# A change to a kernel

A Trainium2 kernel in Tile. Each change is traced through the code before it is run; then its result is given, and at the end why.

## The inputs

From the reference program:

~~~python
D_MODEL = 1024
BATCH = 1
SEQ = 2048
DEPTH = 1
DEC_BATCH = 8
DEC_SEQ = 16
PAST_LEN = 256
CHUNK = 64
WINDOW = 128
N_WIN_CHUNKS = WINDOW // CHUNK
ATTN_WIDTH = D_MODEL // 2
N_HEADS = 8
HEAD_DIM = ATTN_WIDTH // N_HEADS
N_KV_HEADS = 2
GQA_GROUP = N_HEADS // N_KV_HEADS
Q_DIM = N_HEADS * HEAD_DIM
KV_DIM = N_KV_HEADS * HEAD_DIM
POOL_WIDTH = D_MODEL - ATTN_WIDTH
POOL_WINDOWS = (2, 4, 8, 16)
N_POOL_GROUPS = len(POOL_WINDOWS)
POOL_GROUP_DIM = POOL_WIDTH // N_POOL_GROUPS
POOL_HIST = max(POOL_WINDOWS) - 1
IN_PROJ_DIM = Q_DIM + 2 * KV_DIM + POOL_WIDTH
D_FF = 4 * D_MODEL
PLE_DIM = 256
RMS_EPS = 1e-6
kernel_name = "hymba_swa_sink_pool_stream_step"
_drawn_inputs = setup_inputs
def setup_inputs(seed: int = 0) -> dict:
    key = jax.random.key(seed)
    ks = jax.random.split(key, 24)
    f32 = jnp.float32
    def nrm(k, shape, scale=1.0):
        return jax.random.normal(k, shape, f32) * scale
    def gain(k, shape):
        return 1.0 + 0.05 * jax.random.normal(k, shape, f32)
    return {
        "x_prompt": nrm(ks[0], (BATCH, SEQ, D_MODEL)),
        "x_sample": nrm(ks[1], (DEC_BATCH, DEC_SEQ, D_MODEL)),
        "cache_k": nrm(ks[2], (DEPTH, DEC_BATCH, WINDOW, N_KV_HEADS, HEAD_DIM)),
        "cache_v": nrm(ks[3], (DEPTH, DEC_BATCH, WINDOW, N_KV_HEADS, HEAD_DIM)),
        "state_pool": nrm(ks[4], (DEPTH, DEC_BATCH, POOL_HIST, POOL_WIDTH)),
        "p_prompt": nrm(ks[5], (DEPTH, BATCH, SEQ, PLE_DIM)),
        "p_sample": nrm(ks[6], (DEPTH, DEC_BATCH, DEC_SEQ, PLE_DIM)),
        "ln_mix": gain(ks[7], (DEPTH, D_MODEL)),
        "w_in": nrm(ks[8], (DEPTH, D_MODEL, IN_PROJ_DIM), D_MODEL ** -0.5),
        "attn_sinks": nrm(ks[9], (DEPTH, N_HEADS), 0.5),
        "g_attn_out": gain(ks[10], (DEPTH, ATTN_WIDTH)),
        "w_pool": nrm(ks[11], (DEPTH, N_POOL_GROUPS, POOL_GROUP_DIM, POOL_GROUP_DIM), POOL_GROUP_DIM ** -0.5),
        "pool_scale": 0.5 + 0.05 * jax.random.normal(ks[12], (DEPTH, POOL_WIDTH), f32),
        "g_pool_out": gain(ks[13], (DEPTH, POOL_WIDTH)),
        "w_out": nrm(ks[14], (DEPTH, D_MODEL, D_MODEL), D_MODEL ** -0.5),
        "ln_ffn": gain(ks[15], (DEPTH, D_MODEL)),
        "w_up": nrm(ks[16], (DEPTH, D_MODEL, D_FF), D_MODEL ** -0.5),
        "w_down": nrm(ks[17], (DEPTH, D_FF, D_MODEL), D_FF ** -0.5),
        "ln_ple": gain(ks[18], (DEPTH, D_MODEL)),
        "w_ple_gate": nrm(ks[19], (DEPTH, D_MODEL, D_MODEL), D_MODEL ** -0.5),
        "w_ple_proj": nrm(ks[20], (DEPTH, PLE_DIM, D_MODEL), PLE_DIM ** -0.5),
        "ln_final": gain(ks[21], (D_MODEL,)),
    }
def setup_inputs(seed=0):
    import zlib
    import numpy as np
    out = dict(_drawn_inputs(seed))
    spreads = {}
    factors = {'attn_sinks': 8.0, 'ln_ple': 25.7}
    for name, (base, spread) in spreads.items():
        noise = np.random.default_rng([zlib.crc32(name.encode()), seed]).standard_normal(out[name].shape)
        drawn = base * np.exp(spread * noise) if base else spread * noise
        out[name] = __import__('jax').numpy.asarray(drawn.astype(out[name].dtype))
    for name, factor in factors.items():
        out[name] = (out[name] * factor).astype(out[name].dtype)
    return out
~~~

## The kernel

This version passes the check below. Parts that the changes do not touch are left out, as marked.

~~~python
from contextlib import ExitStack
import concourse.bass as bass
import concourse.tile as tile
from concourse import mybir
from concourse._compat import with_exitstack
F32 = mybir.dt.float32
F32R = mybir.dt.float32r
I32 = mybir.dt.int32
AF = mybir.ActivationFunctionType
ALU = mybir.AluOpType
AX = mybir.AxisListType
PSUM = bass.MemoryType.PSUM
DRAM = bass.MemoryType.DRAM
P = 128
D = 1024
KT = D // P
SEQ = 2048
NSTREAM = 8
TDEC = 16
NSAMP = NSTREAM * TDEC
NTOK = SEQ + NSAMP
BLOCKS = [256, 384, 384, 384, 384, 384]
STARTS = [sum(BLOCKS[:i]) for i in range(len(BLOCKS))]
SEQ_A = "I0 P1 M0 A0 K0 S0 I1 P2 M1 K1 I2 R0 A1 O0 P3 F0 R1 M2 K2 I3 A2 O1 R2 M3 F1 P4 K3 O2 A3 F2 P5 R3 I4 M4 O3 A4 F3 K4 I5 R4 M5 K5 A5 O4 F4 R5"
NXR = 4
TAGS = ("ms ms ms ms ms").split()
LOENG = [lambda nc: nc.vector]
ADENG = [lambda nc: nc.gpsimd]
QLENG = lambda nc: nc.vector
NQ1, NQ2 = 12, 13
NWR, NWL, NWH = 6, 5, 5
ROWS = {"xr": NXR, "sqa": 5, "sqt": 2, "rt": 2, "ot": 2}
NPR = [128] + BLOCKS[1:]
TILE0 = [sum(NPR[:i]) // P for i in range(len(NPR))]
CUTS = [256, 620, 984, 1348, 1712, 2072, 2432]
HALVES = []
for t0, t1 in zip(CUTS, CUTS[1:]):
    HALVES.append([])
    while t0 < t1:
        u = t0 % NTOK
        b = max(i for i in range(len(BLOCKS)) if STARTS[i] <= u)
        e = min(t1 - t0, STARTS[b] + BLOCKS[b] - u)
        HALVES[-1].append((b, u - STARTS[b], u - STARTS[b] + e))
        t0 += e
HN = [sum(c1 - c0 for _, c0, c1 in h) for h in HALVES]
HSTART = [sum(HN[:i]) for i in range(len(HN))]
HMAX = max(HN)
OPS = ("B11", "T2", "B21", "T1", "T3", "B22", "T4")
WOPS = ("A11", "S2", "A12", "S1", "S3", "S4", "A22")
NMAX = max(BLOCKS)
NQT = 4
NG = 4
HIST = 15
POOL_W = (2, 4, 8, 16)
WINDOW = 128
FT = 32
FCH = 4
NCH = FT // FCH
NPAIR = FT // 2
EPS = 1e-6
NEG = -1.0e30
NKEY = WINDOW + TDEC
C_GMIX, C_GFFN, C_GPLE, C_GFIN, C_GOUT = 0, 8, 16, 24, 32
C_PSC = 40
C_SINK = 44
C_SINKC = 52
C_W = 53
@with_exitstack
def hymba_step(ctx: ExitStack, tc: tile.TileContext, ins, outs):
    nc = tc.nc
    (xT, pT, ckT, cv, spT, w_in, w_out, w_up, w_down, w_gate, w_ple, w_pool, cvec, cshape) = ins
    (yT, k_out, v_out, pool_p_out, pool_s_out) = outs
    def xblk(t, k, b):
        o = STARTS[b] * k * P
        return t[o : o + P * k * BLOCKS[b]].rearrange("(p k n) -> p k n", p=P, k=k)
    const = ctx.enter_context(tc.tile_pool(name="const", bufs=1))
    wp = ctx.enter_context(tc.tile_pool(name="wp", bufs=3))
    quads = ctx.enter_context(tc.tile_pool(name="quads", bufs=NQ1))
    tmp = ctx.enter_context(tc.tile_pool(name="tmp", bufs=3))
    dram = ctx.enter_context(tc.tile_pool(name="dram", bufs=1, space=DRAM))
    pst = ctx.enter_context(tc.tile_pool(name="pst", bufs=2, space=PSUM))
    nc.scalar.preload_act_table_set("natural_log_exp_and_others")
    cv_sb = const.tile([P, C_W], F32, name="cv_sb")
    nc.sync.dma_start(out=cv_sb, in_=cvec)
    ones = const.tile([P, P], F32, name="ones")
    eps_t = const.tile([P, 1], F32, name="eps_t")
    nc.vector.memset(ones, 1.0)
    nc.vector.memset(eps_t, EPS)
    def half(t, k, h):
        o = HSTART[h] * k * P
        return t[o : o + P * k * HN[h]].rearrange("(p k n) -> p k n", p=P, k=k)
    rsd = [dram.tile([P, n], F32, name=f"rsd{b}") for b, n in enumerate(BLOCKS)]
    x1d = [dram.tile([P, KT, n], F32, name=f"x1d{b}") for b, n in enumerate(BLOCKS)]
    PS_BUFS = {"mm": 2, "sc": 2, "tr": 2, "pv": 1, "ms": 1}
    def ps_tile(tag, nm):
        return pst.tile([P, 512], F32, tag=tag, name=nm, bufs=PS_BUFS[tag])
    cnt = [0]
    dn_ring = [0]
    def ps_dn(nm):
        dn_ring[0] += 1
        return ps_tile(("mm", "mm", "pv")[dn_ring[0] % 3], nm)
    class WU:
        def __init__(self, units):
            self.units = units
        def hi(self, k):
            return self.units[k // 4][0][:, k % 4, :]
        def lo(self, k):
            return self.units[k // 4][1][:, k % 4, :]
    def load_u(src, eng=None):
        raw = wp.tile([P, 4, P], F32, tag="wr", name="wraw", bufs=NWR)
        nc.sync.dma_start(out=raw, in_=src)
        cnt[0] += 1
        return split_u(raw, eng or (nc.vector if cnt[0] % 2 else nc.gpsimd))
    def split_u(raw, eng):
        hi = wp.tile([P, 4, P], F32R, tag="wh", name="whi", bufs=NWH)
        lo = wp.tile([P, 4, P], F32R, tag="wl", name="wlo", bufs=NWL)
        split(raw, hi, lo, eng)
        return hi, lo
    def load_w(src, ktiles):
        return WU([load_u(src[:, k : k + 4, :]) for k in range(0, ktiles, 4)])
    def mm3(ps, whl, xs, first=True, last=True):
        n = len(xs)
        for i, (wk, (xh, xl)) in enumerate(xs):
            nc.tensor.matmul(ps, lhsT=whl.hi(wk), rhs=xh, start=first and i == 0, stop=False)
            nc.tensor.matmul(ps, lhsT=whl.lo(wk), rhs=xh, start=False, stop=False)
            nc.tensor.matmul(ps, lhsT=whl.hi(wk), rhs=xl, start=False, stop=last and i == n - 1)
    def ks(xt, N, kk):
        return [(k, (at8(xt[0], k)[:, :N], at8(xt[1], k)[:, :N])) for k in kk]
    def at8(qs, k):
        return qs[k // 4][:, k % 4, :]
    def split(src, hi, lo, lo_eng):
        nc.scalar.copy(out=hi, in_=src)
        lo_eng.tensor_tensor(out=lo, in0=src, in1=hi.bitcast(F32), op=ALU.subtract)
    class SumSq:
        def __init__(self, n, acc=None):
            self.n = n
            self.acc = acc if acc is not None else tmp.tile([P, NMAX], F32, tag="sqa", name="sqa", bufs=5)
            self.first = True
            self.last_sig = None
        def add(self, ap, c0=0, eng=nc.gpsimd, t=None):
            n = ap.shape[-1]
            o = self.acc[:, c0 : c0 + n]
            if self.first:
                self.last = nc.scalar.activation(out=o, in_=ap, func=AF.Square)
                self.first = False
            else:
                t = (t if t is not None else tmp.tile([P, NMAX], F32, tag="sqt", name="sqt", bufs=2))[:, :n]
                self.last = nc.scalar.activation(out=t, in_=ap, func=AF.Square)
                eng.tensor_tensor(out=o, in0=o, in1=t, op=ALU.add)
        def rstd_dve(self, dim, pstile):
# ... lines 151 to 153 left out
            y, u = (tmp.tile([P, NMAX], F32, tag="rt", name="rs_t", bufs=2)[:, :n] for _ in range(2))
            v = self.acc[:, :n]
            V = nc.vector
# ... lines 157 to 167 left out
        def rstd_load(self, dim, pstile):
            last = self.last_sig if self.last_sig is not None else self.last
            with tc.issue_after(last.ins if hasattr(last, "ins") else last):
                nc.scalar.preload_act_table_set("natural_log_exp_and_others")
            return self.rstd(dim, pstile)
        def rstd(self, dim, pstile):
            n = self.n
            ps = pstile[:, :n]
            nc.tensor.matmul(ps, lhsT=ones, rhs=self.acc[:, :n], start=True, stop=True)
            return self.rstd_ps(dim, ps)
        def rstd_ps(self, dim, ps):
            n = self.n
            u = self.acc[:, :n]
            y = tmp.tile([P, NMAX], F32, tag="rt", name="rs_t", bufs=2)[:, :n]
            nc.scalar.activation(out=u, in_=ps, func=AF.Ln, scale=1.0 / dim, bias=eps_t)
            nc.scalar.activation(out=y, in_=u, func=AF.Exp, scale=-0.5)
            nc.vector.scalar_tensor_tensor(out=u, in0=ps, scalar=EPS * dim, in1=y, op0=ALU.add, op1=ALU.mult)
            nc.vector.scalar_tensor_tensor(out=u, in0=u, scalar=-0.5 / dim, in1=y, op0=ALU.mult, op1=ALU.mult)
            nc.vector.scalar_tensor_tensor(out=u, in0=u, scalar=1.5, in1=y, op0=ALU.add, op1=ALU.mult)
            return u
    def gain_split(src, g, hi, lo, eng):
        c = cv_sb[:, g : g + 1]
        nc.scalar.activation(out=hi, in_=src, func=AF.Copy, scale=c)
        eng.scalar_tensor_tensor(out=lo, in0=src, scalar=c, in1=hi.bitcast(F32), op0=ALU.mult, op1=ALU.subtract)
    def row_tile(nm):
        return tmp.tile([P, NMAX], F32, tag="xr", name=nm, bufs=NXR)
    def load_norm(b, src, g, hl, rstd):
        N = BLOCKS[b]
        sq = SumSq(N)
        for k in range(KT):
            x = row_tile("x")[:, :N]
            nc.sync.dma_start(out=x, in_=src[:, k, :])
            gain_split(x, g + k, at8(hl[0], k)[:, :N], at8(hl[1], k)[:, :N], LOENG[k % len(LOENG)](nc))
            sq.add(x, eng=ADENG[k % len(ADENG)](nc))
        return rstd(sq)
    def hl_tile(nm):
        return tuple(
            [quads.tile([P, 4, NMAX], F32R, tag="q4", name=nm + c, bufs=NQ1) for _ in range(2)] for c in "hl"
        )
    state = {}
    nb = len(BLOCKS)
    def out_rstd(b):
        st_b = state[b]
        st_b["rb"] = st_b["sqb"].rstd(512, ps_tile(TAGS[3], "ps_ms"))
        st_b["ra"] = st_b["sqa"].rstd(512, ps_tile(TAGS[3], "ps_ms"))
    def out_proj(b, fill=()):
        N = BLOCKS[b]
        st_b = state[b]
        if "rb" not in st_b:
            out_rstd(b)
        rb, ra = st_b["rb"], st_b["ra"]
        sq = st_b["sq1"] = SumSq(N)
        for d in range(KT):
            whl = load_w(w_out[d], KT)
            xr = row_tile("xr")[:, :N]
            nc.sync.dma_start(out=xr, in_=xblk(xT, KT, b)[:, d, :])
            pb_ = ps_tile("mm", "ps_ob")[:, :N]
            mm3(pb_, whl, ks(st_b["mx"], N, range(4, 8)))
            pa_ = ps_tile("mm", "ps_oa")[:, :N]
            mm3(pa_, whl, ks(st_b["mx"], N, range(0, 4)))
            t = tmp.tile([P, NMAX], F32, tag="ot", name="ot", bufs=2)[:, :N]
            nc.vector.tensor_tensor(out=t, in0=pb_, in1=rb, op=ALU.mult)
            nc.gpsimd.tensor_tensor(out=xr, in0=xr, in1=t, op=ALU.add)
            t = tmp.tile([P, NMAX], F32, tag="ot", name="ot", bufs=2)[:, :N]
            nc.vector.tensor_tensor(out=t, in0=pa_, in1=ra, op=ALU.mult)
            nc.vector.tensor_tensor(out=xr, in0=xr, in1=t, op=ALU.add)
            nc.sync.dma_start(out=x1d[b][:, d, :], in_=xr)
            sq.add(xr, eng=nc.gpsimd)
            if d % 2 and fill:
                fill.pop(0)()
    def out_fin(b):
        rs = state[b]["sq1"].rstd(D, ps_tile("ms", "ps_ms"))
        nc.sync.dma_start(out=rsd[b], in_=rs)
    with tc.tile_pool(name="pa", bufs=2) as pa:
        mask = pa.tile([P, 256], F32, name="mask", bufs=1)
        ident = pa.tile([P, P], F32, name="ident", bufs=1)
        invc = pa.tile([P, NG, 16], F32, name="invc", bufs=1)
        pgain = pa.tile([P, NG], F32, name="pgain", bufs=1)
        nsink = pa.tile([P, 9], F32, name="nsink", bufs=1)
        wpool_h = pa.tile([P, NG, P], F32R, name="wpool_h", bufs=1)
        wpool_l = pa.tile([P, NG, P], F32R, name="wpool_l", bufs=1)
        NVP = 7
        vph = [pa.tile([P, 192], F32R, name=f"vph{i}", bufs=1) for i in range(NVP)]
        vpl = [pa.tile([P, 192], F32R, name=f"vpl{i}", bufs=1) for i in range(NVP)]
        ext = pa.tile([P, NG, HIST + NMAX], F32, name="ext", bufs=1)
        smp_v = pa.tile([P, NSAMP], F32, name="smp_v", bufs=1)
        def consts():
            nc.sync.dma_start(out=mask, in_=cshape[:, 0:256])
            nc.sync.dma_start(out=ident, in_=cshape[:, 256:384])
            nc.sync.dma_start(out=invc, in_=cshape[:, 384:448].rearrange("p (g j) -> p g j", g=NG))
            wpool_raw = pa.tile([P, NG, P], F32, tag="at", name="wpool_raw", bufs=3)
            nc.sync.dma_start(out=wpool_raw, in_=w_pool)
            split(wpool_raw, wpool_h, wpool_l, nc.gpsimd)
            nc.vector.tensor_scalar(
                out=nsink, in0=cv_sb[:, C_SINK : C_SINK + 9], scalar1=-1.0, scalar2=None, op0=ALU.mult
            )
            nc.vector.tensor_tensor(
                out=pgain, in0=cv_sb[:, C_PSC : C_PSC + NG], in1=cv_sb[:, C_GOUT + 4 : C_GOUT + 8], op=ALU.mult
            )
            for t in vph + vpl:
                nc.gpsimd.memset(t[:, 64:128].bitcast(F32), 0.0)
            nc.gpsimd.memset(ext[:, :, 0:HIST], 0.0)
        def pool_mix(b, L):
            st_b = state[b]
            mh, ml = st_b["mx"]
            for g, w in enumerate(POOL_W):
# ... lines 274 to 276 left out
                while step < w:
                    nxt = pa.tile([P, HIST + NMAX], F32, tag="pt", name="pt", bufs=2)
# ... lines 279 to 287 left out
                dt = pa.tile([P, HIST + NMAX], F32, tag="pt", name="dt", bufs=2)[:, :L]
# ... lines 289 to 297 left out
                t = pa.tile([P, HIST + NMAX], F32, tag="pt", name="sqb", bufs=2)[:, :L] if g else o
# ... lines 299 to 305 left out
        def pool_mix4(b, src, S, L, col):
            W = HIST + L
            w2 = [
                pa.tile([P, NQT, 256], F32, tag="pm", name="pw").rearrange("p a k -> p (a k)")[
# ... lines 310 to 323 left out
            dt = pa.tile([P, NQT, P], F32, tag="at", name="dt4", bufs=3)
            for g, w in enumerate(POOL_W):
# ... lines 326 to 329 left out
                if S == 1:
                    h16 = pa.tile([P, 16], F32, tag="h16", name="h16", bufs=1)
# ... lines 332 to 341 left out
            bt = pa.tile([P, NQT, P], F32, tag="at", name="bt4", bufs=3)
# ... lines 343 to 345 left out
        def put_a(b, po, c, st_b_sq=None, g0=0):
# ... lines 347 to 349 left out
            t = pa.tile([P, NQT, P], F32, tag="at", name="at", bufs=3)
# ... lines 351 to 354 left out
            a = pa.tile([P, NQT, P], F32, tag="at", name="ag", bufs=3)
# ... lines 356 to 358 left out
        def attn_tile(b, i):
# ... lines 360 to 365 left out
            J = (1,) if first else (0, 1)
            c0 = 128 if first else 0
            nk = 256 - c0
            st = pa.tile([P, 4, 8], F32, tag="st", name="st")
            rmax, negm, den, esk = (st[:, j, :] for j in range(4))
            pt = []
            for kv in range(2):
                r = slice(kv * 64, kv * 64 + 64)
                pm = pa.tile([P, NQT, 256], F32, tag="pm", name="pm")
# ... lines 375 to 416 left out
            for kv in range(2):
                for j in J:
# ... lines 419 to 421 left out
                    ph = pa.tile([P, NQT, P], F32R, tag="ph", name="ph")
                    pl = pa.tile([P, NQT, P], F32R, tag="pl", name="pl")
# ... lines 424 to 431 left out
        def attn_sample(b, c):
            st_b = state[b]
            qh, ql = st_b["q"]
            kh, kl = st_b["k"]
            rm = pa.tile([P, 4, NSTREAM], F32, tag="st", name="rm")
            sv = nsink[:, 8:9]
            asm = pa.tile([P, NQT, P], F32, tag="at", name="asm", bufs=3)
            for s in range(NSTREAM):
                ps = ps_tile("sc", "ps_ssc")
                o = ps[:, :NKEY]
                buf = pa.tile([P, NQT, P], F32, tag="at", name="sbuf", bufs=3).rearrange("p t q -> p (t q)")
                qbd, cvs, kc = buf[:, 0:P], buf[:, P : 2 * P], buf[:, 2 * P : 2 * P + NKEY]
                new = slice(s * TDEC, (s + 1) * TDEC)
                nc.sync.dma_start(out=kc[:, 0:WINDOW], in_=ckT[:, s, :])
                nc.sync.dma_start(out=cvs, in_=cv[:, s, :])
                nc.vector.memset(qbd, 0.0)
                for kv in range(2):
                    r = slice(kv * 64, kv * 64 + 64)
                    qn = (r, slice(None), slice(c + s * TDEC, c + (s + 1) * TDEC))
                    nc.vector.tensor_tensor(
                        out=qbd[r, kv * 64 : kv * 64 + 64].rearrange("p (t q) -> p t q", t=NQT),
                        in0=qh[qn].bitcast(F32), in1=ql[qn].bitcast(F32), op=ALU.add,
                    )
                kn = (slice(None), slice(WINDOW + c + s * TDEC, WINDOW + c + (s + 1) * TDEC))
                nc.vector.tensor_tensor(
                    out=kc[:, WINDOW:NKEY], in0=kh[kn].bitcast(F32), in1=kl[kn].bitcast(F32), op=ALU.add
                )
                nc.tensor.matmul(o, lhsT=qbd, rhs=kc, start=True, stop=True)
                mx, ng, dn, ek = (rm[:, i, s : s + 1] for i in range(4))
                nc.vector.tensor_reduce(out=mx, in_=o, axis=AX.X, op=ALU.max)
                nc.vector.tensor_scalar(out=ng, in0=mx, scalar1=-0.125, scalar2=sv, op0=ALU.mult, op1=ALU.min)
                nc.vector.tensor_tensor(out=ek, in0=ng, in1=sv, op=ALU.subtract)
                nc.scalar.activation(out=ek, in_=ek, func=AF.Exp)
                pm, ptc = kc, qbd
                ptn = buf[0:TDEC, 2 * P : 4 * P].rearrange("p (a q) -> p a q", a=2)
                nc.scalar.activation(out=pm, in_=o, func=AF.Exp, scale=0.125, bias=ng, accum_out=dn)
                nc.vector.tensor_tensor(out=dn, in0=dn, in1=ek, op=ALU.add)
                nc.vector.reciprocal(out=dn, in_=dn)
                nc.vector.tensor_scalar(out=pm, in0=pm, scalar1=dn, scalar2=None, op0=ALU.mult)
                tp = ps_tile("tr", "ps_str").rearrange("p (t q) -> p t q", t=NQT)
                nc.tensor.transpose(tp[:, 0, :], pm[:, 0:128], ident)
                nc.tensor.transpose(tp[0:TDEC, 1, :], pm[:, 128:NKEY], ident)
                nc.tensor.transpose(tp[0:TDEC, 2, :], smp_v[:, new], ident)
                nc.scalar.copy(out=ptc, in_=tp[:, 0, :])
                nc.vector.tensor_copy(out=ptn, in_=tp[0:TDEC, 1:3, :])
                oo = tp[:, 3, :]
                nc.tensor.matmul(oo, lhsT=cvs, rhs=ptc, start=True, stop=False)
                nc.tensor.matmul(oo, lhsT=ptn[:, 1, :], rhs=ptn[:, 0, :], start=False, stop=True)
                for kv in range(2):
                    r = slice(kv * 64, kv * 64 + 64)
                    nc.scalar.copy(
                        out=asm[r, :, s * TDEC : (s + 1) * TDEC],
                        in_=oo[r, kv * 64 : kv * 64 + 64].rearrange("p (t q) -> p t q", t=NQT),
                    )
            put_a(b, asm, c)
        def prologue0():
            N = BLOCKS[0]
            xh, xl = hl_tile("xn")
            src = xblk(xT, KT, 0)
            w0 = []
            ps = ps_tile("ms", "ps_ms")[:, :N]
            sq = SumSq(N)
            xt = [pa.tile([P, NQT, 256], F32, tag="pm", name="x0").rearrange("p a k -> p (a k)") for _ in range(2)]
            xt += [pa.tile([P, NQT, P], F32, tag="at", name="x0", bufs=3).rearrange("p a k -> p (a k)") for _ in range(2)]
            xt = [xt[i // 2][:, i % 2 * N : i % 2 * N + N] for i in range(4)] + [t[:, :N] for t in xt[2:]]
            for k in range(KT):
                x = xt[k] if k < len(xt) else row_tile("x0")[:, :N]
                nc.sync.dma_start(out=x, in_=src[:, k, :])
                if k < 2:
                    w0.append(load_u(w_in[0][:, 4 * k : 4 * k + 4, :], eng=nc.vector))
                gain_split(x, C_GMIX + k, at8(xh, k)[:, :N], at8(xl, k)[:, :N], nc.vector)
                if k % 2:
                    nc.scalar.activation(out=x, in_=x, func=AF.Square)
                else:
                    nc.gpsimd.tensor_tensor(out=x, in0=x, in1=x, op=ALU.mult)
                nc.tensor.matmul(ps, lhsT=ones, rhs=x, start=k == 0, stop=k == KT - 1)
            state[0] = {"xn": (xh, xl), "w0": WU(w0), "rs": sq.rstd_ps(D, ps)}
        def prologue(b):
            xn = hl_tile("xn")
            rs = load_norm(b, xblk(xT, KT, b), C_GMIX, xn, lambda sq: sq.rstd(D, ps_tile(TAGS[4], "ps_ms")))
            state[b] = {"xn": xn, "rs": rs}
        def in_proj(b):
            N = BLOCKS[b]
            samp, last = b == 0, b == nb - 1
            NP = NPR[b]
            st_b = state[b]
            kh = pa.tile([P, WINDOW + NMAX], F32R, tag="kh", name="kh")
            kl = pa.tile([P, WINDOW + NMAX], F32R, tag="kl", name="kl")
            qh = pa.tile([P, NQT, NMAX], F32R, tag="qh", name="qh")
            ql = pa.tile([P, NQT, NMAX], F32R, tag="ql", name="ql")
            st_b["q"], st_b["k"] = (qh, ql), (kh, kl)
            if b:
                pn = NPR[b - 1]
                for a, o in zip((kh, kl), state[b - 1]["k"]):
                    nc.gpsimd.tensor_copy(out=a[:, 0:WINDOW], in_=o[:, pn : pn + WINDOW].bitcast(F32))
                nc.gpsimd.tensor_copy(out=ext[:, :, 0:HIST], in_=ext[:, :, pn : pn + HIST])
            if samp:
                o = HIST + NP
                exs = ext[:, :, o : o + NSTREAM * (HIST + TDEC)].rearrange("p g (s l) -> p g s l", s=NSTREAM)
                for g in range(NG):
                    nc.sync.dma_start(out=exs[:, g, :, 0:HIST], in_=spT[:, g])
                st_b["exs"] = exs
            for e in range(10):
                rs = st_b["rs"]
                whl = st_b["w0"] if b == 0 and e == 0 else load_w(w_in[e], KT)
                ps = ps_tile("mm", "ps_in")[:, :N]
                mm3(ps, whl, ks(st_b["xn"], N, range(KT)))
                if e == 1 or e >= 6:
                    z = None
                else:
                    z = tmp.tile([P, NMAX], F32, tag="ot", name="z", bufs=2)[:, :N]
                    nc.vector.tensor_tensor(out=z, in0=ps, in1=rs, op=ALU.mult)
                if e == 0:
                    split(z, kh[:, WINDOW : WINDOW + N], kl[:, WINDOW : WINDOW + N], nc.vector)
                    if samp:
                        nc.sync.dma_start(out=k_out[:, WINDOW:], in_=z[:, NP:N])
                    if last:
                        nc.sync.dma_start(out=k_out[:, 0:WINDOW], in_=z[:, NP - WINDOW : NP])
                elif e == 1:
                    vT = row_tile("vT")
                    nc.vector.tensor_tensor(out=vT[:, :N], in0=ps, in1=rs, op=ALU.mult)
                    if samp:
                        nc.gpsimd.tensor_copy(out=smp_v, in_=vT[:, NP:N])
                        nc.sync.dma_start(out=v_out[:, WINDOW:], in_=vT[:, NP:N])
                    if last:
                        nc.sync.dma_start(out=v_out[:, 0:WINDOW], in_=vT[:, NP - WINDOW : NP])
                    for i in range(NP // P):
                        gt = TILE0[b] + i
                        tp = ps_tile(TAGS[0], "ps_vt")[:, :P]
                        nc.tensor.transpose(tp, vT[:, i * P : (i + 1) * P], ident)
                        sp = lambda t: t.rearrange("p (a c) -> p a c", c=64)[:, 0:3:2, :]
                        split(
                            tp.rearrange("p (a c) -> p a c", c=64), sp(vph[gt % NVP]), sp(vpl[gt % NVP]), nc.vector
# ... lines 565 to 568 left out
                else:
# ... lines 570 to 573 left out
                    if samp:
                        nc.vector.tensor_tensor(
                            out=exs[:, g, :, HIST : HIST + TDEC],
                            in0=ps[:, NP:N].rearrange("p (s q) -> p s q", s=NSTREAM),
                            in1=rs[:, NP:N].rearrange("p (s q) -> p s q", s=NSTREAM),
                            op=ALU.mult,
                        )
        def mixers(b):
            N = BLOCKS[b]
            st_b = state[b]
            st_b["mx"] = hl_tile("mx")
            st_b["sqb"] = SumSq(N)
            st_b["sqa"] = SumSq(N)
        def attn(b):
            for i in range(NPR[b] // P):
                attn_tile(b, i)
        def pool(b):
            if b:
                pool_mix(b, NPR[b])
            else:
                pool_mix4(b, state[b]["exs"], NSTREAM, TDEC, P)
                for g in range(NG):
                    nc.sync.dma_start(out=pool_s_out[:, g], in_=state[b]["exs"][:, g, :, TDEC : TDEC + HIST])
                pool_mix4(b, ext[:, :, : HIST + P].rearrange("p g (s l) -> p g s l", s=1), 1, P, 0)
            if b == nb - 1:
                nc.sync.dma_start(out=pool_p_out, in_=ext[:, :, NPR[b] : NPR[b] + HIST])
        acts = {
            "P": prologue, "I": in_proj, "M": mixers, "A": attn, "K": pool, "S": lambda b: attn_sample(b, NPR[b]),
            "R": out_rstd, "O": out_proj, "F": out_fin,
        }
        prologue0()
        consts()
        for step in SEQ_A.split():
            acts[step[0]](int(step[1]))
    with tc.tile_pool(name="pb", bufs=2) as pb:
        Q1, Q2 = 0, 1
        free = [NQ1, NQ2]
        pool_of = {}
        def take(nm, prefer=Q2):
            p = prefer if free[prefer] else 1 - prefer
            assert free[p], nm
            free[p] -= 1
            if p == Q1:
                t = quads.tile([P, 4, NMAX], F32R, tag="q4", name=nm, bufs=NQ1)
            else:
                t = pb.tile([P, 4, HMAX], F32R, tag="q4b", name=nm, bufs=NQ2)
            pool_of[id(t)] = (p, t)
            return t
        def drop(*ts):
            for t in ts:
                free[pool_of.pop(id(t))[0]] += 1
        def row(tag, nm, n, dt=F32):
            return tmp.tile([P, NMAX], dt, tag=tag, name=nm, bufs=ROWS[tag])[:, :n]
        def pieces(h):
            o = 0
            for b, c0, c1 in HALVES[h]:
                yield b, slice(c0, c1), slice(o, o + c1 - c0)
                o += c1 - c0
        ops, acc, hq, x2, sqs = {}, {}, {}, {}, {}
        up_ring = [0]
        free[Q1] -= 4
        def comb_begin(s):
            ops[s] = {o: (take(o + "h"), take(o + "l")) for o in OPS}
            n = HN[2 * s]
            rs = [row("sqa", "rs1", n) for _ in range(2)]
            for i in range(2):
                for b, c, o in pieces(2 * s + i):
                    nc.sync.dma_start(out=rs[i][:, o], in_=rsd[b][:, c])
            return rs
        def comb(s, rs, k):
            n = HN[2 * s]
            r = {}
            for kk in range(2):
                for i in range(2):
                    x = r[kk, i] = row("xr", "xc", n)
                    kt = k + 4 * kk
                    for b, c, o in pieces(2 * s + i):
                        nc.sync.dma_start(out=x[:, o], in_=x1d[b][:, kt, c])
                    nc.vector.scalar_tensor_tensor(
                        out=x, in0=x, scalar=cv_sb[:, C_GFFN + kt : C_GFFN + kt + 1], in1=rs[i],
                        op0=ALU.mult, op1=ALU.mult,
                    )
            def put(o, x):
                h, l = ops[s][o]
                split(x, h[:, k, :n], l[:, k, :n], nc.vector)
            def sub(x, a, b):
                nc.gpsimd.tensor_tensor(out=x, in0=a, in1=b, op=ALU.subtract)
            b11, b12, b21, b22 = r[0, 0], r[0, 1], r[1, 0], r[1, 1]
            put("B11", b11)
            sub(b11, b12, b11)
            put("T1", b11)
            put("B22", b22)
            sub(b12, b22, b12)
            put("T3", b12)
            sub(b22, b22, b11)
            put("T2", b22)
            put("B21", b21)
            sub(b21, b21, b22)
            put("T4", b21)
        def comb_steps(s):
            box = []
            return [lambda: box.append(comb_begin(s)) or comb(s, box[0], 0)] + [
                lambda k=k: comb(s, box[0], k) for k in range(1, 4)
            ]
        def up(s, p):
            n = HN[2 * s]
            raw_u = lambda nm: wp.tile([P, 4, P], F32, tag="wr", name=nm, bufs=NWR)
            sum_u = lambda nm: pb.tile([P, 4, P], F32, tag="ws", name=nm, bufs=3)
            raw = {}
            for nm, f, k0 in (("A11", 2 * p, 0), ("A21", 2 * p + 1, 0), ("A22", 2 * p + 1, 4), ("A12", 2 * p, 4)):
                raw[nm] = raw_u(nm)
                nc.sync.dma_start(out=raw[nm], in_=w_up[f][:, k0 : k0 + 4, :])
            def wsum(o, a, b, op):
                nc.gpsimd.tensor_tensor(out=raw[o], in0=raw[a], in1=raw[b], op=op)
            raw["S1"], raw["S2"] = sum_u("S1"), sum_u("S2")
            wsum("S1", "A21", "A22", ALU.add)
            wsum("S2", "S1", "A11", ALU.subtract)
            wt = {"A11": split_u(raw["A11"], nc.vector), "S2": split_u(raw["S2"], nc.vector)}
            raw["S3"] = raw["A21"]
            wsum("S3", "A11", "A21", ALU.subtract)
            raw["S4"] = sum_u("S4")
            wsum("S4", "A12", "S2", ALU.subtract)
            for nm, eng in zip(WOPS[2:], (nc.gpsimd, nc.vector, nc.vector, nc.vector, nc.gpsimd)):
                wt[nm] = split_u(raw[nm], eng)
            def prod(w, o):
                up_ring[0] += 1
                ps = ps_tile(("sc", "tr")[up_ring[0] % 2], "ps_up")[:, :n]
                xh, xl = ops[s][o]
                mm3(ps, WU([wt[w]]), [(k, (xh[:, k, :n], xl[:, k, :n])) for k in range(4)])
                return ps
            hh, hl = hq[s, p] = take("hh"), take("hl")
            def hidden(x, i):
                nc.vector.scalar_tensor_tensor(out=x, in0=x, scalar=0.0, in1=x, op0=ALU.max, op1=ALU.mult)
                split(x, hh[:, i, :n], hl[:, i, :n], nc.vector)
            def add(o, a, b):
                nc.vector.tensor_tensor(out=o, in0=a, in1=b, op=ALU.add)
            x11 = row("rt", "x11", n)
            nc.scalar.copy(out=x11, in_=prod("A11", "B11"))
            u = row("ot", "u", n)
            add(u, prod("S2", "T2"), x11)
            add(x11, prod("A12", "B21"), x11)
            hidden(x11, 0)
            v = row("sqt", "v", n)
            add(v, prod("S1", "T1"), u)
            p7 = prod("S3", "T3")
            add(u, p7, u)
            x22 = row("rt", "x22", n)
            add(x22, p7, v)
            hidden(x22, 3)
            add(v, prod("S4", "B22"), v)
            hidden(v, 1)
            add(u, prod("A22", "T4"), u)
            hidden(u, 2)
            if p == NPAIR - 1:
                drop(*[t for o in OPS for t in ops[s][o]])
        def down_unit(c, d):
            return load_u(w_down[c * (KT // 2) + d // 2][:, 4 * (d % 2) : 4 * (d % 2) + 4, :])
        def down_one(s, c, d, h, wu):
            n = HN[h]
            i = h - 2 * s
            ps = ps_dn("ps_dn")[:, :n]
            xs = []
            for j in range(4):
                hh, hl = hq[s, 2 * c + j // 2]
                xs.append((j, (hh[:, 2 * (j % 2) + i, :n], hl[:, 2 * (j % 2) + i, :n])))
            mm3(ps, wu, xs)
            a = acc[h][d // 4][:, d % 4, :n].bitcast(F32)
            nc.vector.tensor_tensor(out=a, in0=ps, in1=a, op=ALU.add)
            return a
        def acc_load(s):
            for h in (2 * s, 2 * s + 1):
                acc[h] = [take("acc", Q1) for _ in range(2)]
                for i in range(2):
                    for b, c, o in pieces(h):
                        nc.sync.dma_start(
                            out=acc[h][i][:, :, o].bitcast(F32), in_=x1d[b][:, 4 * i : 4 * i + 4, c]
                        )
        def down(s, c):
            for d in range(KT):
                wu = WU([down_unit(c, d)])
                for h in (2 * s, 2 * s + 1):
                    down_one(s, c, d, h, wu)
            drop(*hq[s, 2 * c], *hq[s, 2 * c + 1])
        def down_last(s, fill):
            c = NPAIR // 2 - 1
            for h in (2 * s, 2 * s + 1):
                n = HN[h]
                if h % 2:
                    drop(*[t for q in x2[h - 1] for t in q])
                else:
                    drop(*hq[s, 2 * c], *hq[s, 2 * c + 1])
                x2[h] = [(take("x2h"), take("x2l")) for _ in range(2)]
                sq = sqs[h] = SumSq(n)
                for d in range(KT):
                    a = down_one(s, c, d, h, WU([down_unit(c, d)]))
                    xh, xl = x2[h][d // 4]
                    gain_split(a, C_GPLE + d, xh[:, d % 4, :n], xl[:, d % 4, :n], nc.vector)
                    sq.add(a, eng=nc.gpsimd)
                    if d % 2 and fill:
                        fill.pop(0)()
        def tail(s, h):
            n = HN[h]
            rs = sqs[h].rstd_load(D, ps_tile("ms", "ps_ms"))
            pt = []
            for k in range(2):
                l, hi, r = row("xr", "ptl", n, F32R), row("xr", "pth", n, F32R), row("rt", "ptr", n)
                nc.sync.dma_start(out=r, in_=half(pT, 2, h)[:, k, :])
                split(r, hi, l, nc.gpsimd)
                pt.append((hi, l))
            sq = sqs[h] = SumSq(n)
            very_last = h == len(HALVES) - 1
            xs = [(k, (x2[h][k // 4][0][:, k % 4, :n], x2[h][k // 4][1][:, k % 4, :n])) for k in range(KT)]
            for d in range(KT):
                if d % 2 == 0:
                    wpl = WU([load_u(w_ple[d // 2], eng=nc.gpsimd)])
                whl = WU([load_u(w_gate[d][:, 4 * i : 4 * i + 4, :], eng=nc.gpsimd) for i in range(2)])
                pe = ps_dn("ps_ple")[:, :n]
                mm3(pe, wpl, [(2 * (d % 2) + k, pt[k]) for k in range(2)])
                ps = ps_dn("ps_gt")[:, :n]
                mm3(ps, whl, xs)
                sg = row("ot", "sg", n)
                nc.vector.tensor_tensor(out=sg, in0=ps, in1=rs, op=ALU.mult)
                sq.last_sig = nc.scalar.activation(out=sg, in_=sg, func=AF.Sigmoid)
                nc.vector.tensor_tensor(out=sg, in0=pe, in1=sg, op=ALU.mult)
                a = acc[h][d // 4][:, d % 4, :n].bitcast(F32)
                nc.vector.tensor_tensor(out=a, in0=a, in1=sg, op=ALU.add)
                sq.add(a, eng=nc.vector)
                if very_last:
                    nc.scalar.activation(out=a, in_=a, func=AF.Copy, scale=cv_sb[:, C_GFIN + d : C_GFIN + d + 1])
            if h % 2:
                drop(*[t for q in x2[h] for t in q])
        def finish(h):
            n = HN[h]
            very_last = h == len(HALVES) - 1
            if very_last:
                rs = sqs[h].rstd_load(D, ps_tile("ms", "ps_ms"))
            else:
                rs = sqs[h].rstd_dve(D, ps_tile("ms", "ps_ms"))
            for k in range(KT):
                q = acc[h][k // 4].bitcast(F32)
                a = q[:, k % 4, :n]
                if very_last:
                    (nc.gpsimd if k in (3, 7) else nc.vector).tensor_tensor(out=a, in0=a, in1=rs, op=ALU.mult)
                else:
                    nc.vector.scalar_tensor_tensor(
                        out=a, in0=a, scalar=cv_sb[:, C_GFIN + k : C_GFIN + k + 1], in1=rs,
                        op0=ALU.mult, op1=ALU.mult,
                    )
                if k % 2:
                    (nc.scalar if very_last and k % 4 == 3 else nc.sync).dma_start(
                        out=half(yT, KT, h)[:, k - 1 : k + 1, :], in_=q[:, k % 4 - 1 : k % 4 + 1, :n]
                    )
            drop(*acc[h])
        st = comb_steps(0)
        out_proj(5, st)
        for f in st:
            f()
        out_fin(5)
        free[Q1] += 4
        for s in range(3):
            last = s == 2
            if s == 0:
                up(s, 0)
                up(s, 1)
            else:
                up(s, 0)
                finish(2 * s - 2)
                tail(s - 1, 2 * s - 1)
                up(s, 1)
                finish(2 * s - 1)
            up(s, 2)
            acc_load(s)
            for c in range(NPAIR // 2 - 1):
                down(s, c)
                up(s, 2 * c + 3)
                if 2 * c + 4 < NPAIR:
                    up(s, 2 * c + 4)
            fill = [] if last else comb_steps(s + 1)
            down_last(s, fill)
            for f in fill:
                f()
            tail(s, 2 * s)
            if last:
                finish(2 * s)
                tail(s, 2 * s + 1)
                finish(2 * s + 1)
def _prep(i):
    import numpy as np
    c = np.ascontiguousarray
    def blocked(full, k):
        full = full.reshape(NTOK, k, P)
        return np.concatenate(
            [full[s : s + n].transpose(2, 1, 0).reshape(-1) for s, n in zip(STARTS, BLOCKS)]
        )
    def halved(full, k):
        full = np.concatenate([full, full]).reshape(2 * NTOK, k, P)
        return np.concatenate([full[a:e].transpose(2, 1, 0).reshape(-1) for a, e in zip(CUTS, CUTS[1:])])
    def stripes(w):
        kk, e = w.shape
        return c(w.reshape(kk // P, P, e // P, P).transpose(2, 1, 0, 3))
    def cols(v):
        return v.reshape(-1, P).T
    def tokens(prompt, sample):
        return np.concatenate([prompt[: NPR[0]], sample.reshape(NSAMP, -1), prompt[NPR[0] :]])
# ... lines 878 to 881 left out
    )
    w_in = i["w_in"][0]
    w_in = np.concatenate([w_in[:, 512:640], w_in[:, 640:768], w_in[:, :512][:, qperm], w_in[:, 768:]], axis=1)
    w_out = i["w_out"][0]
    w_out = np.concatenate([w_out[:512][qperm], w_out[512:]], axis=0)
# ... lines 887 to 926 left out
_OUTS = [
# ... lines 928 to 933 left out
def build(nc, shapes):
    ins = [nc.dram_tensor("in_" + n, s, F32, kind="ExternalInput").ap() for n, s in shapes]
    outs = [nc.dram_tensor("out_" + n, s, F32, kind="ExternalOutput").ap() for n, s in _OUTS]
    with tile.TileContext(nc, schedule_with_timeline_sim=True) as tc:
        hymba_step(tc, ins, outs)
# ... lines 939 to 951 left out
    def kvo(a):
        a = np.ascontiguousarray(a.T)
        return a[:P].reshape(1, 1, WINDOW, 2, 64), a[P:].reshape(1, NSTREAM, TDEC, 2, 64)
# ... lines 955 to 967 left out
~~~

## The check

Each version is built for the chip and then run in the instruction-level simulator with its race detector on. The run must end, and the outputs must be finite and agree with the reference within bounds. A version can fail by a data race, a semaphore race, a deadlock, NaN or inf, wrong values, a read of memory that it has not written, or a refusal by the build. The simulator fills memory that was never written with NaN and refuses most reads of bytes that still belong to an earlier tile. Tile gives a tile its slot at its first write; tiles of one tag take their slots in the order in which the code first writes them, while other ready work may be reordered; a deadlock over slots is found when the kernel is built.

## Change 1, to the kernel above

~~~diff
--- before.py
+++ after.py
@@ -21,18 +21,18 @@
 NTOK = SEQ + NSAMP
 BLOCKS = [256, 384, 384, 384, 384, 384]
 STARTS = [sum(BLOCKS[:i]) for i in range(len(BLOCKS))]
-SEQ_A = "I0 P1 M0 A0 K0 S0 I1 P2 M1 K1 I2 R0 A1 O0 P3 F0 R1 M2 K2 I3 A2 O1 R2 M3 F1 P4 K3 O2 A3 F2 P5 R3 I4 M4 O3 A4 F3 K4 I5 R4 M5 K5 A5 O4 F4 R5"
+SEQ_A = "I0 P1 M0 A0 K0 S0 I1 P2 M1 K1 I2 R0 A1 O0 P3 F0 R1 M2 K2 I3 A2 O1 R2 M3 F1 P4 K3 O2 A3 F2 P5 R3 I4 C0 M4 O3 A4 C1 F3 K4 I5 C2 R4 M5 K5 C3 A5 O4 F4 R5"
 NXR = 4
 TAGS = ("ms ms ms ms ms").split()
 LOENG = [lambda nc: nc.vector]
 ADENG = [lambda nc: nc.gpsimd]
 QLENG = lambda nc: nc.vector
-NQ1, NQ2 = 12, 13
+NQ1, NQ2 = 12, 12
 NWR, NWL, NWH = 6, 5, 5
 ROWS = {"xr": NXR, "sqa": 5, "sqt": 2, "rt": 2, "ot": 2}
 NPR = [128] + BLOCKS[1:]
 TILE0 = [sum(NPR[:i]) // P for i in range(len(NPR))]
-CUTS = [256, 620, 984, 1348, 1712, 2072, 2432]
+CUTS = [256, 624, 992, 1360, 1728, 2080, 2432]
 HALVES = []
 for t0, t1 in zip(CUTS, CUTS[1:]):
     HALVES.append([])
@@ -116,8 +116,26 @@
         lo = wp.tile([P, 4, P], F32R, tag="wl", name="wlo", bufs=NWL)
         split(raw, hi, lo, eng)
         return hi, lo
-    def load_w(src, ktiles):
-        return WU([load_u(src[:, k : k + 4, :]) for k in range(0, ktiles, 4)])
+    saved = {}
+    def load_w(src, ktiles, key, b):
+        if key in saved:
+            units = []
+            for dh, dl in saved[key]:
+                hi = wp.tile([P, 4, P], F32R, tag="wh", name="whi", bufs=NWH)
+                lo = wp.tile([P, 4, P], F32R, tag="wl", name="wlo", bufs=NWL)
+                nc.sync.dma_start(out=hi.bitcast(F32), in_=dh)
+                nc.sync.dma_start(out=lo.bitcast(F32), in_=dl)
+                units.append((hi, lo))
+            return WU(units)
+        units = [load_u(src[:, k : k + 4, :]) for k in range(0, ktiles, 4)]
+        if b == 1:
+            saved[key] = []
+            for i, (hi, lo) in enumerate(units):
+                dh, dl = (dram.tile([P, 4, P], F32, name=f"ws{key}{i}{c}") for c in "hl")
+                nc.sync.dma_start(out=dh, in_=hi.bitcast(F32))
+                nc.sync.dma_start(out=dl, in_=lo.bitcast(F32))
+                saved[key].append((dh, dl))
+        return WU(units)
     def mm3(ps, whl, xs, first=True, last=True):
         n = len(xs)
         for i, (wk, (xh, xl)) in enumerate(xs):
@@ -218,7 +236,7 @@
         rb, ra = st_b["rb"], st_b["ra"]
         sq = st_b["sq1"] = SumSq(N)
         for d in range(KT):
-            whl = load_w(w_out[d], KT)
+            whl = load_w(w_out[d], KT, f"o{d}", b)
             xr = row_tile("xr")[:, :N]
             nc.sync.dma_start(out=xr, in_=xblk(xT, KT, b)[:, d, :])
             pb_ = ps_tile("mm", "ps_ob")[:, :N]
@@ -235,6 +253,58 @@
             sq.add(xr, eng=nc.gpsimd)
             if d % 2 and fill:
                 fill.pop(0)()
+    def row(tag, nm, n, dt=F32):
+        return tmp.tile([P, NMAX], dt, tag=tag, name=nm, bufs=ROWS[tag])[:, :n]
+    def pieces(h):
+        o = 0
+        for b, c0, c1 in HALVES[h]:
+            yield b, slice(c0, c1), slice(o, o + c1 - c0)
+            o += c1 - c0
+    comb_dram = [
+        {o: [dram.tile([P, 4, HN[2 * s]], F32, name=f"cd{s}{o}{c}") for c in "hl"] for o in OPS} for s in range(3)
+    ]
+    comb_rs = {}
+    def comb(s, k, row_hl, row_rs):
+        n = HN[2 * s]
+        if k == 0:
+            comb_rs[s] = [row_rs("rs1", n) for _ in range(2)]
+            for i in range(2):
+                for b, c, o in pieces(2 * s + i):
+                    nc.sync.dma_start(out=comb_rs[s][i][:, o], in_=rsd[b][:, c])
+        rs = comb_rs[s]
+        r = {}
+        for kk in range(2):
+            for i in range(2):
+                x = r[kk, i] = row("xr", "xc", n)
+                kt = k + 4 * kk
+                for b, c, o in pieces(2 * s + i):
+                    nc.sync.dma_start(out=x[:, o], in_=x1d[b][:, kt, c])
+                nc.vector.scalar_tensor_tensor(
+                    out=x, in0=x, scalar=cv_sb[:, C_GFFN + kt : C_GFFN + kt + 1], in1=rs[i],
+                    op0=ALU.mult, op1=ALU.mult,
+                )
+        def put(o, x):
+            h, l = row_hl("ch", n), row_hl("cl", n)
+            split(x, h, l, nc.vector)
+            for t, d in zip((h, l), comb_dram[s][o]):
+                nc.sync.dma_start(out=d[:, k, :], in_=t.bitcast(F32))
+        def sub(x, a, b):
+            nc.gpsimd.tensor_tensor(out=x, in0=a, in1=b, op=ALU.subtract)
+        b11, b12, b21, b22 = r[0, 0], r[0, 1], r[1, 0], r[1, 1]
+        put("B11", b11)
+        sub(b11, b12, b11)
+        put("T1", b11)
+        put("B22", b22)
+        sub(b12, b22, b12)
+        put("T3", b12)
+        sub(b22, b22, b11)
+        put("T2", b22)
+        put("B21", b21)
+        sub(b21, b21, b22)
+        put("T4", b21)
+    def comb_first(k):
+        wr = lambda dt: lambda nm, n: wp.tile([P, 512], dt, tag="wr", name=nm, bufs=NWR)[:, :n]
+        comb(0, k, wr(F32R), wr(F32))
     def out_fin(b):
         rs = state[b]["sq1"].rstd(D, ps_tile("ms", "ps_ms"))
         nc.sync.dma_start(out=rsd[b], in_=rs)
@@ -533,7 +603,7 @@
                 st_b["exs"] = exs
             for e in range(10):
                 rs = st_b["rs"]
-                whl = st_b["w0"] if b == 0 and e == 0 else load_w(w_in[e], KT)
+                whl = st_b["w0"] if b == 0 and e == 0 else load_w(w_in[e], KT, f"i{e}", b)
                 ps = ps_tile("mm", "ps_in")[:, :N]
                 mm3(ps, whl, ks(st_b["xn"], N, range(KT)))
                 if e == 1 or e >= 6:
@@ -599,7 +669,7 @@
                 nc.sync.dma_start(out=pool_p_out, in_=ext[:, :, NPR[b] : NPR[b] + HIST])
         acts = {
             "P": prologue, "I": in_proj, "M": mixers, "A": attn, "K": pool, "S": lambda b: attn_sample(b, NPR[b]),
-            "R": out_rstd, "O": out_proj, "F": out_fin,
+            "R": out_rstd, "O": out_proj, "F": out_fin, "C": comb_first,
         }
         prologue0()
         consts()
@@ -622,63 +692,19 @@
         def drop(*ts):
             for t in ts:
                 free[pool_of.pop(id(t))[0]] += 1
-        def row(tag, nm, n, dt=F32):
-            return tmp.tile([P, NMAX], dt, tag=tag, name=nm, bufs=ROWS[tag])[:, :n]
-        def pieces(h):
-            o = 0
-            for b, c0, c1 in HALVES[h]:
-                yield b, slice(c0, c1), slice(o, o + c1 - c0)
-                o += c1 - c0
         ops, acc, hq, x2, sqs = {}, {}, {}, {}, {}
         up_ring = [0]
         free[Q1] -= 4
-        def comb_begin(s):
-            ops[s] = {o: (take(o + "h"), take(o + "l")) for o in OPS}
+        def comb_load(s, names):
             n = HN[2 * s]
-            rs = [row("sqa", "rs1", n) for _ in range(2)]
-            for i in range(2):
-                for b, c, o in pieces(2 * s + i):
-                    nc.sync.dma_start(out=rs[i][:, o], in_=rsd[b][:, c])
-            return rs
-        def comb(s, rs, k):
-            n = HN[2 * s]
-            r = {}
-            for kk in range(2):
-                for i in range(2):
-                    x = r[kk, i] = row("xr", "xc", n)
-                    kt = k + 4 * kk
-                    for b, c, o in pieces(2 * s + i):
-                        nc.sync.dma_start(out=x[:, o], in_=x1d[b][:, kt, c])
-                    nc.vector.scalar_tensor_tensor(
-                        out=x, in0=x, scalar=cv_sb[:, C_GFFN + kt : C_GFFN + kt + 1], in1=rs[i],
-                        op0=ALU.mult, op1=ALU.mult,
-                    )
-            def put(o, x):
-                h, l = ops[s][o]
-                split(x, h[:, k, :n], l[:, k, :n], nc.vector)
-            def sub(x, a, b):
-                nc.gpsimd.tensor_tensor(out=x, in0=a, in1=b, op=ALU.subtract)
-            b11, b12, b21, b22 = r[0, 0], r[0, 1], r[1, 0], r[1, 1]
-            put("B11", b11)
-            sub(b11, b12, b11)
-            put("T1", b11)
-            put("B22", b22)
-            sub(b12, b22, b12)
-            put("T3", b12)
-            sub(b22, b22, b11)
-            put("T2", b22)
-            put("B21", b21)
-            sub(b21, b21, b22)
-            put("T4", b21)
-        def comb_steps(s):
-            box = []
-            return [lambda: box.append(comb_begin(s)) or comb(s, box[0], 0)] + [
-                lambda k=k: comb(s, box[0], k) for k in range(1, 4)
-            ]
+            for o in names:
+                ops.setdefault(s, {})[o] = (take(o + "h"), take(o + "l"))
+                for t, d in zip(ops[s][o], comb_dram[s][o]):
+                    nc.sync.dma_start(out=t[:, :, :n].bitcast(F32), in_=d)
         def up(s, p):
             n = HN[2 * s]
             raw_u = lambda nm: wp.tile([P, 4, P], F32, tag="wr", name=nm, bufs=NWR)
-            sum_u = lambda nm: pb.tile([P, 4, P], F32, tag="ws", name=nm, bufs=3)
+            sum_u = lambda nm: pb.tile([P, 4, P], F32, tag="ws", name=nm, bufs=2)
             raw = {}
             for nm, f, k0 in (("A11", 2 * p, 0), ("A21", 2 * p + 1, 0), ("A22", 2 * p + 1, 4), ("A12", 2 * p, 4)):
                 raw[nm] = raw_u(nm)
@@ -771,15 +797,21 @@
                     sq.add(a, eng=nc.gpsimd)
                     if d % 2 and fill:
                         fill.pop(0)()
+        pts = {}
+        def row_p(nm, n):
+            return pb.tile([P, HMAX], F32R, tag="pq", name=nm, bufs=4)[:, :n]
+        def embed_load(h):
+            n = HN[h]
+            pts[h] = []
+            for k in range(2):
+                l, hi, r = row_p("ptl", n), row_p("pth", n), row("xr", "ptr", n)
+                nc.sync.dma_start(out=r, in_=half(pT, 2, h)[:, k, :])
+                split(r, hi, l, nc.gpsimd)
+                pts[h].append((hi, l))
         def tail(s, h):
             n = HN[h]
             rs = sqs[h].rstd_load(D, ps_tile("ms", "ps_ms"))
-            pt = []
-            for k in range(2):
-                l, hi, r = row("xr", "ptl", n, F32R), row("xr", "pth", n, F32R), row("rt", "ptr", n)
-                nc.sync.dma_start(out=r, in_=half(pT, 2, h)[:, k, :])
-                split(r, hi, l, nc.gpsimd)
-                pt.append((hi, l))
+            pt = pts[h]
             sq = sqs[h] = SumSq(n)
             very_last = h == len(HALVES) - 1
             xs = [(k, (x2[h][k // 4][0][:, k % 4, :n], x2[h][k // 4][1][:, k % 4, :n])) for k in range(KT)]
@@ -824,37 +856,37 @@
                         out=half(yT, KT, h)[:, k - 1 : k + 1, :], in_=q[:, k % 4 - 1 : k % 4 + 1, :n]
                     )
             drop(*acc[h])
-        st = comb_steps(0)
-        out_proj(5, st)
-        for f in st:
-            f()
+        comb_load(0, OPS)
+        out_proj(5)
         out_fin(5)
         free[Q1] += 4
         for s in range(3):
             last = s == 2
-            if s == 0:
-                up(s, 0)
-                up(s, 1)
-            else:
-                up(s, 0)
+            up(s, 0)
+            if s:
                 finish(2 * s - 2)
+                embed_load(2 * s - 1)
                 tail(s - 1, 2 * s - 1)
-                up(s, 1)
+            up(s, 1)
+            if s:
                 finish(2 * s - 1)
             up(s, 2)
             acc_load(s)
             for c in range(NPAIR // 2 - 1):
                 down(s, c)
+                if not last and 1 <= c <= 4:
+                    comb(s + 1, c - 1, row_p, lambda nm, n: row("sqa", nm, n))
                 up(s, 2 * c + 3)
                 if 2 * c + 4 < NPAIR:
                     up(s, 2 * c + 4)
-            fill = [] if last else comb_steps(s + 1)
-            down_last(s, fill)
-            for f in fill:
-                f()
+            embed_load(2 * s)
+            down_last(s, [] if last else [lambda o=o: comb_load(s + 1, [o]) for o in OPS[:6]])
+            if not last:
+                comb_load(s + 1, OPS[6:])
             tail(s, 2 * s)
             if last:
                 finish(2 * s)
+                embed_load(2 * s + 1)
                 tail(s, 2 * s + 1)
                 finish(2 * s + 1)
 def _prep(i):
~~~

### Trace

1. Hunks in order.
 - Constants: `SEQ_A` gains C0 to C3, `NQ2` goes 13 to 12, and `CUTS` moves.
 - `load_w` takes key and b. Block 1 stores its split weights to DRAM tiles `ws…`; later blocks DMA them into tags `wh`/`wl`.
 - `out_proj` and `in_proj` pass keys.
 - `row`, `pieces` and `comb` move up. `comb` now stores its operands to `comb_dram`, using tags `xr`, plus `wr` (phase A) or `pq`/`sqa` (phase B). `acts` gains "C".
 - `comb_load` takes quads and DMAs operands in. `ws` goes 3 to 2.
 - `embed_load` moves the pT split into `pq` (4 bufs), with its raw row in `xr`.
 - The main loop is reordered.

2. CUTS. HN = 368, 368, 368, 368, 352, 352, sum 2176 = NTOK, and both halves of each s are equal, as `n = HN[2 * s]` needs. Half 0 is block 1 cols 0:368. Half 1 is block 1 368:384 and block 2 0:352. Half 2 is block 2 352:384 and block 3 0:336. Half 5 is block 5 288:384 and block 0 0:256. HMAX is 368, within NMAX 384, 512 columns of a bank and 512 columns of a `wr` tile. The host side builds from CUTS in `halved`; the rest of it is left out. Closed.

3. Does C0 read x1d or rsd before they are written? `comb(0, …)` touches blocks 1 and 2. In `SEQ_A`, O1 F1 O2 F2 all stand before C0. comb(1) needs blocks 2 to 4 and comb(2) blocks 4, 5 and 0; both follow `out_fin(5)` in code. DRAM tiles get Tile's dependencies as rsd did. Closed by `out_fin` preceding each.

4. Saved weights. Block 0 loads plainly (I0, O0). I1 and O1 store every key, and I2 and O2 onward read them. Names `wsi00h` to `wsi91l` and `wso…` are distinct (single digits). Each writer `nc.sync.dma_start(out=dh, in_=hi.bitcast(F32))` fills all of [P, 4, P]. Both sides are bitcast to F32, so the SP queue sees no cast, which the Trainium skill (DMA page) reserves for GpSimd. The bits come back as rounded, so lhsT values are the same. Could the builder object to an F32R matmul operand whose writer is F32? The kept code memsets `t[:, 64:128].bitcast(F32)` inside vph, an F32R tile, but the lines that use those columns are left out. No printed line refuses it; the Trainium skill does not say. A residual risk.

5. Phase A slots. `comb_first` puts two rs rows in `wr` at C0, last read in C3. Of 6 slots, 4 remain for load_u and for the pair of each `put`. Could a ring order block? Slots come from a free pool, and the kept code already holds acc across many later hq tiles of one tag, so the held pair just reduces the count. By C0 most weights bypass `wr` through `saved`. `xr`: comb takes all 4 rows. Each is loaded, used and released within that call, while earlier xr rows (vT, out_proj) finish without anything from comb. No cycle.

6. `ws` with 2 slots. S1 and S2 fill both; S4 = A12 − S2 needs a slot while reading S2, so it needs S1's. S1's last readers are in `split_u(raw["S1"])`, which stands later in code. Is that a cycle? S1's split needs the fourth `wh` slot out of 5, after A11, S2, A12; none depends on S4. A12's lo is on gpsimd and S4's sum too, but the blocked sum is not ready work and the others may pass it. The same dependence on later code already holds for `wh`: seven splits precede the first prod with 5 slots. S1 then frees, S4 is written, and its split waits for prod A11. The next up's S1 takes S2's slot. Closed.

7. Counts of `take`. free = [12, 12], then [8, 12]. comb_load(0) takes 14: [6, 0], then +4 gives [10, 0]. up 0, 1, 2: [4, 0]; acc_load takes 4: [0, 0]. Each c: down drops 4, two ups take 4. At c = 6 up 15 takes 2, then ops drop: [4, 12]. down_last(0): drop hq, [8, 12]; x2[0], [8, 8]; four fills B11 T2 B21 T1, [8, 0]; drop x2[0] and take x2[1], [8, 0]; T3 B22, [4, 0]; T4, [2, 0].
 s = 1: up 0 [0, 0], finish(0) [2, 0], tail(0,1) drops x2[1] [2, 4], up 1 [2, 2], finish(1) [4, 2], up 2 [4, 0], acc [0, 0]. At c = 6 it ends at [8, 8] with hq 14 and 15 in Q2. down_last(1) again ends at [2, 0]. s = 2 begins alike and loads nothing further. No assert fires.

8. Real slots, which counts run ahead of. In s = 0 q4b holds x2[0] (4) and 8 operand tiles, so x2[1] waits for tail(0,0), later in code. Does tail(0,0) need x2[1]? It reads x2[0], pts[0] and acc[0]. Tags before it (`wh`, `wr`, `sqt`, PSUM) are released by half 1's weight splits, matmuls, adds and squares, none of which reads x2. Only gain_split waits. In s = 1 hq 14 and 15 occupy 4 of q4b: x2[2], B11 and T2 fill it, and B21 and T1 wait for half 3's matmuls, which need nothing from them; then x2[3] waits for tail(1,2). No loop.

9. `pq`. comb(s+1) runs at c = 1..4 with k = 0..3, each pair released by its DMA. embed_load(2s) then holds all 4 until tail(s, 2s) ends; embed_load(2s+1) follows that tail in code. Last pass: embed_load(4), tail, finish, embed_load(5). Every tail finds pts[h] written. hi and l keep their order in `pts[h].append((hi, l))`.

10. Completeness of operands: k = 0..3 each write `d[:, k, :]` for all n columns and all seven names, and comb_load reads the full tile afterwards. Fills: six names, eight pop points; T4 follows. In-place chain b11, b12, b22, b21 is unchanged, and split copies precede the overwrite through tracked dependencies.

11. Space in pb: q4b 12 × 5888 = 70656 against 13 × 5824 = 75712; ws −2048; pq +4 × 1472 = 5888. Net −1216 bytes, and phase A pools do not grow. gpsimd operands stay in SBUF, and `sqa` holds 2 rs plus running sums within 5.

12. Forecast: no fault was found. The riskiest new access is S4's write into S1's slot, closed by S1's split depending on nothing from S4; next come DMA-written F32R weights, whose bits are already rounded. A pass is expected, with a small remaining chance of a build refusal or a slot deadlock.

Verdict before the run: it passes the check (chance of passing: 80 in 100).

### Result

The version passed the check. It also gave the right result on a Trainium2 chip.

## Why change 1 passed

A near version deadlocked:

~~~text
DeadlockException: Deadlock detected!
Tile sqa_5746 (needed by I-5790, InstActivation from kernel.py::162) is waiting for a slot of tag 'sqa' (without tag= or offset=, a tile's tag is its name) of pool 'tmp' (bufs=5); all of that tag's slots are held by rs1_5675, rs1_5676, sqa_4327, sqa_4328, sqa_5221.
Tile xr_6029 (needed by I-6030, InstDMACopy from kernel.py::241) is waiting for a slot of tag 'xr' (without tag= or offset=, a tile's tag is its name) of pool 'tmp' (bufs=4); all of that tag's slots are held by xr_5755, xr_5891, xr_5937, xr_5983.
[cut]
~~~

From that version to this one:

~~~diff
--- before.py
+++ after.py
@@ -265,8 +265,8 @@
     ]
     comb_rs = {}
-    def comb(s, k, row_hl):
+    def comb(s, k, row_hl, row_rs):
         n = HN[2 * s]
         if k == 0:
-            comb_rs[s] = [row("sqa", "rs1", n) for _ in range(2)]
+            comb_rs[s] = [row_rs("rs1", n) for _ in range(2)]
             for i in range(2):
                 for b, c, o in pieces(2 * s + i):
@@ -304,5 +304,6 @@
         put("T4", b21)
     def comb_first(k):
-        comb(0, k, lambda nm, n: wp.tile([P, 512], F32R, tag="wr", name=nm, bufs=NWR)[:, :n])
+        wr = lambda dt: lambda nm, n: wp.tile([P, 512], dt, tag="wr", name=nm, bufs=NWR)[:, :n]
+        comb(0, k, wr(F32R), wr(F32))
     def out_fin(b):
         rs = state[b]["sq1"].rstd(D, ps_tile("ms", "ps_ms"))
@@ -875,5 +876,5 @@
                 down(s, c)
                 if not last and 1 <= c <= 4:
-                    comb(s + 1, c - 1, row_p)
+                    comb(s + 1, c - 1, row_p, lambda nm, n: row("sqa", nm, n))
                 up(s, 2 * c + 3)
                 if 2 * c + 4 < NPAIR:
~~~

The easiest place to break was the pair of `rs1` rows that `comb` keeps from k = 0 to k = 3. In phase A those calls are C0 to C3, and between them stand M4, O3, M5 and others. `mixers` allocates two `SumSq` accumulators and `out_proj` a third, all of tag `sqa` with five slots.

The near version took the rows with `row("sqa", "rs1", n)` in both phases. Its message lists the five holders as `rs1_5675`, `rs1_5676` and three `sqa` tiles, with `sqa_5746` waiting for a slot for an activation. `xr_6029`, wanted by a DMA copy, waits behind four held `xr` tiles. The rest of the cycle is cut off; likely the `xr` rows wait on work behind the blocked accumulator, while the `rs1` rows can only be freed by C3, which stands later.

This version passes `wr(F32)` as `row_rs` in `comb_first`, so in phase A the rows sit in two of the six `wr` slots and `sqa` keeps its five for the accumulators. By C0 most weights come through `saved` straight into `wh` and `wl`, so `wr` has room. In phase B the rows still use `sqa`, where the attention accumulators are no longer being created. The message names the tiles that hold the slots; that a tile keeps its slot until its last access is how Tile releases tiles, and the message does not state it.

The trace in hindsight. The forecast was right. Step 5 decided it: it saw the two `rs` rows in `wr` from C0 to C3 with four slots left. Its reason was thin: "the held pair just reduces the count" is exactly how the near version deadlocked in `sqa`; what helps `wr` is that later blocks load from `saved` and that each pair of a `put` is released by its DMA.

Step 10's "eight pop points" is right: `if d % 2 and fill` over eight d gives four per half, and the fill list is consumed in `down_last` across two halves, so eight in total; the number stands, so no step there fails. Step 11's sums recount to −1216 bytes.

Steps 6 and 8 rested on reasoning about ready work; the pass settles them for the build. Step 4's doubt about DMA-written F32R operands is settled too, by the pass and the chip run.

To carry over. When a change keeps a tile alive across several scheduled steps, count the other tiles of its tag first written between its first write and last read, and check that its last reader does not wait behind them.
